# A change to a kernel

A Trainium2 kernel in raw Bass. Each change is traced through the code before it is run; then its result is given, and at the end why.

## The inputs

From the reference program:

~~~python
D_MODEL = 2048
BATCH = 1
SEQ = 256
DEPTH = 1
DEC_BATCH = 8
DEC_SEQ = 4
PAST_LEN = 1024
PAGE_SIZE = 128
MLSTM_HEADS = 8
MLSTM_DH = 128
MLSTM_W = MLSTM_HEADS * MLSTM_DH
MLSTM_CHUNK = 64
MOBA_HEADS = 8
MOBA_DH = 128
MOBA_W = MOBA_HEADS * MOBA_DH
MOBA_BLOCK = 256
MOBA_TOPK = 3
MOBA_QCHUNK = 32
N_MEM = 256
XATTN_HEADS = 4
XATTN_DH = 128
XATTN_W = XATTN_HEADS * XATTN_DH
D_FF = -(-8 * D_MODEL // (3 * 256)) * 256
NORM_EPS = 1e-6
IN_SPLITS = (MLSTM_W, MLSTM_W, MLSTM_W, MLSTM_W, 2 * MLSTM_HEADS, MOBA_W, MOBA_W, MOBA_W, D_MODEL, D_MODEL)
IN_WIDTH = sum(IN_SPLITS)
IN_OFFSETS = tuple(sum(IN_SPLITS[:i + 1]) for i in range(len(IN_SPLITS) - 1))
kernel_name = 'hybrid_mlstm_moba_xattn_decode_step'
~~~

The reference program's inputs, by name, type and shape:

~~~text
x_prompt: float32 [1, 256, 2048]
x_sample: float32 [8, 4, 2048]
cache_k: float32 [1, 80, 128, 8, 128]
cache_v: float32 [1, 80, 128, 8, 128]
cache_mem_k: float32 [1, 8, 256, 4, 128]
cache_mem_v: float32 [1, 8, 256, 4, 128]
state_C: float32 [1, 8, 8, 128, 128]
state_n: float32 [1, 8, 8, 128]
state_m: float32 [1, 8, 8]
page_table: int32 [8, 8]
mem_prompt: float32 [1, 256, 2048]
norm_mix: float32 [1, 2048]
w_in: float32 [1, 2048, 11280]
b_if: float32 [1, 16]
mh_gain: float32 [1, 1024]
w_proj_m: float32 [1, 1024, 2048]
w_proj_a: float32 [1, 1024, 2048]
w_out: float32 [1, 2048, 2048]
norm_xattn: float32 [1, 2048]
norm_mem: float32 [1, 2048]
w_xq: float32 [1, 2048, 512]
w_xk: float32 [1, 2048, 512]
w_xv: float32 [1, 2048, 512]
w_xo: float32 [1, 512, 2048]
norm_ffn: float32 [1, 2048]
w_ffn_gate: float32 [1, 2048, 5632]
w_ffn_up: float32 [1, 2048, 5632]
w_ffn_down: float32 [1, 5632, 2048]
norm_final: float32 [2048]
~~~

## The kernel

This version passes the check below. Parts that the changes do not touch are left out, as marked.

~~~python
import numpy as np
import concourse.bass as bass
from concourse import mybir
from contextlib import ExitStack
F32 = mybir.dt.float32
F32R = mybir.dt.float32r
I32 = mybir.dt.int32
ACT = mybir.ActivationFunctionType
ALU = mybir.AluOpType
AX = mybir.AxisListType.X
ds = bass.ds
P = 128
D = 2048
KT = D // P
TP, NB, TS = 256, 8, 4
NS = NB * TS
NT = TP + NS
# ... lines 18 to 22 left out
MEM = 256
# ... lines 24 to 27 left out
EPS = 1e-6
# ... lines 29 to 41 left out
def constants():
    at = np.arange(P)
# ... lines 44 to 79 left out
class Phase:
# ... lines 81 to 93 left out
    def slot(self, u):
        return self.slots[u]
# ... lines 96 to 103 left out
    def conv(self, i, c):
        return i * self.convs + (self.conv0 + c)
    def half(self, c):
        return (self.conv0 + c) % 2
    def bank(self, t):
        return (self.tile0 + t) % 2
    def evacs(self, i, t):
        return i * (self.tiles // 2) + (self.tile0 + t) // 2
def wait(eng, sem, value):
    if not (isinstance(value, int) and value <= 0):
        eng.wait_ge(sem, value)
# ... lines 115 to 129 left out
    def run(self, ins):
        ins.then_inc(self.sem, 1)
        self.k += 1
    def sync(self):
        self.eng.wait_ge(self.sem, self.i * self.per + (self.base + self.k))
def build(nc, a, o):
# ... lines 136 to 146 left out
    p_wo = Phase(plan, 4, [two] * 2, 4, 4)
# ... lines 148 to 153 left out
    p_up, p_dn = [], []
# ... lines 155 to 158 left out
    with ctx:
        arena_at = (nc.sbuf_base + 31) // 32 * 32
        top = [arena_at]
        def at(name, shape, offset, dt=F32):
            return nc.alloc_sbuf_tensor_at(name, shape, dt, offset=offset)
        def put(name, shape, dt=F32):
            off = top[0]
            n = 4 * int(np.prod(shape[1:]))
            top[0] = off + (n + 31) // 32 * 32
            assert top[0] <= nc.sbuf_usable_end, (name, top[0])
            return at(name, shape, off, dt)
# ... lines 170 to 172 left out
        wh = [put(f"w_hi{s}", [P, KT, P], F32R) for s in range(2)]
        wl = [put(f"w_lo{s}", [P, KT, P], F32R) for s in range(2)]
        xT_at = top[0]
        xT = put("xT", [P, KT, NT])
        xn_at = top[0]
        xh, xl = put("xn_hi", [P, KT, NT], F32R), put("xn_lo", [P, KT, NT], F32R)
# ... lines 179 to 181 left out
        ones = put("ones", [P, P])
# ... lines 183 to 195 left out
        xuh, xul = at("x_first_hi", [P, KT, NT], free0, F32R), at("x_first_lo", [P, KT, NT], xT_at, F32R)
        xs = at("x_with_gain", [P, KT, NT], xn_at + 4 * KT * NT)
        top[0] = ha0
        htmp = put("m_htmp", [P, 2, NT])
        gT = at("m_gT", [16, NT], ha0)
        arow = at("m_arow", [H, 2, NT], ha0)
# ... lines 202 to 207 left out
        noutS, noutP = put("m_noutS", [64, P]), put("m_noutP", [H, P])
        mq, mk, mv, mo = [put(f"m_{n}T", [P, 2, NT]) for n in "qkvo"]
# ... lines 210 to 216 stand in the diff
        gm, g, ng, wprev, emm, wend, den, rden, rd2, ss, sc = [put(f"m_s{n}", [P, 3, 2]) for n in range(11)]
        decay = put("m_decay", [P, 2, NB])
        gl8, qn8, wsel = put("m_gl8", [32, 2, NB]), put("m_qn8", [32, 2, NB]), put("m_wsel", [32, 2, NB])
        qn = put("m_qn", [32, 2])
        mqpad = at("m_qpad", [P, 2, NB * (NS + TS)], xT_at + 32 * NT)
        qc, tq = at("m_qc", [P, 2 * P], xT_at + 40 * NT), put("m_tq", [32, 2, P])
        cP = put("m_cP", [P, 2, P + 1])
        ntA = put("m_ntA", [P, 2, NB])
        top[0] = s0
        qs, ks = put("a_qs", [P, H, NS]), put("a_ks", [P, H, NS])
        Vs = put("a_Vs", [NS, H, P])
        aq, ak, av = [at(f"a_{n}T", [P, 2, NT], xT_at + 4 * 2 * NT * i) for i, n in enumerate("qkv")]
# ... lines 229 to 235 left out
        top[0] = s0 + 4 * (2 * H * NS + H * P)
# ... lines 237 to 239 left out
        top[0] = (top[0] + 31) // 32 * 32
        assert top[0] <= moba_p
        top[0] = moba_p
# ... lines 243 to 252 left out
        top[0] = s0 + 4 * KT * NT
# ... lines 254 to 256 left out
        top[0] = moba_end
# ... lines 258 to 263 left out
        top[0] = s0
        U2 = put("x_u", [P, KT, NT])
        ut = at("x_tmp", [P, NT], moba_end)
        top[0] = s0
        memT = put("c_memT", [P, KT, MEM])
        behind = top[0]
        top[0] = behind + 4 * XH * NT
        msum, msq = put("c_mem_sum", [P, MEM]), put("c_mem_sq", [P, 2, MEM])
        xsum, xsq2 = put("c_x_sum", [P, NT]), put("c_x_sq", [P, 2, NT])
        qms, qr, qu = [put(f"c_x_{n}", [P, NT]) for n in ("ms", "r", "u")]
        top[0] = free0
# ... lines 275 to 277 left out
        top[0] = s0
# ... lines 279 to 281 left out
        top[0] = xn_at
        xrow = put("c_rows", [P, 2, XH * DH])
        xP, xPT = put("c_P", [P, XH, 2, MEM]), put("c_PT", [P, XH, 2 * MEM])
        octx = put("c_ctx", [P, XH, NT])
        ctxh, ctxl = [at(f"c_ctx_{n}", [P, XH, NT], free0 + i * 4 * XH * NT, F32R) for i, n in enumerate(("hi", "lo"))]
        xmx, xsm = put("c_max", [P, XH, 2]), put("c_sum", [P, XH, 2])
        smx, ssm = put("c_smax", [P, 2]), put("c_ssum", [P, 2])
        assert top[0] <= xn_end
        top[0] = behind
        xq = put("c_qT", [P, XH, NT])
        xDP, xPTs = put("c_Ps", [P, 2, MEM]), put("c_PTs", [P, 4, P])
        xqpad = put("c_qpad", [P, NB, XH * (NS + TS)])
        top[0] = free0
# ... lines 295 to 301 stand in the diff
        ytile = put("y_tile", [P, 2, NT])
        yss, yms, yr, yu = put("y_ss", [P, 3, 8]), put("y_ms", [P, 3]), put("y_r", [P, 3]), put("y_u", [P, 3])
        assert top[0] <= xn_end
        B = [ctx.enter_context(nc.psum_tensor(f"bank{b}", [P, 512], F32)) for b in range(8)]
        G = B[0:2]
# ... lines 307 to 309 left out
        def sems(prefix, names):
            return [sem(prefix + n) for n in names.split()]
        const_in, ones_set, params_in, outs = sems("", "const_in ones_set params_in small_outputs_stored")
        landed = [sem(f"raw_landed{s}") for s in range(RING)]
        slot_read = [sem(f"slot_read{s}") for s in range(RING)]
# ... lines 315 to 322 stand in the diff
        dch, ach, pch = sems("", "dve_order act_order pool_order")
        g_step = sem("gate_step_done")
        g_t, g_tok, g_abs, g_lf, g_cum, g_a, g_aT, g_aTs = range(1, 9)
        (m_mem, m_zero, m_arow, m_s1, m_g, m_em, m_w, m_ktr, m_kc, m_gl, m_gls, m_we, m_sw, m_s2, m_swt, m_kw,
         m_vx, m_s3, m_hs, m_sq, m_ms, m_sc, m_hsr, m_s4, m_tmp, m_hi, m_lo, m_cadd, m_cp, m_cdec, m_c0in, m_c0s,
         m_cps, m_vtr, m_vc, m_n, m_nt, m_no) = sems("m_", "buffers_set m0_zeroed arow scores g_ready em_ready "
            "w_ready k_transposed k_copied glast_psum glast_exponents wend_ready sw_ready sw_transposed swt_copied "
            "kw_ready vexp_ready numerators numerators_copied squares meansq rstd h_scaled "
            "h_transposed tmp_ready h_hi h_lo c_added cp_ready c_decayed c_in c_stored cp_stored v_transposed v_copied "
            "n_ready n_transposed n_out_ready")
        (a_s1, a_x, a_p, a_pn, a_ptr, a_ptc, a_pv, a_tmp, a_hi, a_lo, a_ktr, a_kc, a_vtr, a_vc, a_ks, a_vs, a_vcp, a_qs) = sems(
            "a_", "scores x_ready p_ready p_scaled p_transposed pt_copied pv tmp_ready h_hi h_lo k_transposed k_copied "
            "v_transposed v_copied k_stored v_stored v_sample_copied q_sample_copied")
        (d_tab, d_pg, d_q, d_step, d_l, d_rl, d_ptr, d_ptc, d_pv, d_va, d_ht, d_h,
         d_hi, d_lo) = sems("d_", "table_in pages_in q_ready step_of_batch_done "
            "p_summed rsum_ready p_transposed pt_copied pv h_rows h_transposed h_ready h_hi h_lo")
        mem_in = sem("c_memory_in")
        x_u, x_uhi, x_ulo, x_back = sems("x_", "u_ready u_hi u_lo loaded_again")
        kv_landed = [sem(f"pages_landed{r}") for r in range(4)]
        kv_read = [sem(f"pages_read{q}") for q in range(2)]
        pm_landed, pm_read = sems("pm_", "landed read")
        landed.append(pm_landed)
        slot_read.append(pm_read)
        (c_kvt, c_kvc, c_out, c_step, c_pv, c_sc, c_st, c_rows, c_sstep, c_spv, c_ctx, c_chi, c_clo, c_xo) = sems("c_",
            "kv_transposed kv_copied kv_stored prompt_step_done pv s_scores_done s_h_rows s_h_transposed sample_step_done "
# ... lines 348 to 354 stand in the diff
        d_sc, d_sm, d_p, D_STEPS = 1, 2, 3, 3
        block = ctx.enter_context(nc.Block())
# ... lines 357 to 359 left out
        def src256(s, j):
            return raw[s][:].rearrange("p (k c) -> p k c", c=256)[:, :, j * P:(j + 1) * P]
        def like(half, src):
            k, c = src.shape[1:]
            return half[:].rearrange("p k c -> p (k c)")[:, 0:k * c].rearrange("p (k c) -> p k c", c=c)
# ... lines 365 to 376 left out
        def _(sp):
            def x_load(c):
                sp.dma_start(xT[:, 4 * c:4 * c + 4, :], a["x"][:, 4 * c:4 * c + 4, :]).then_inc(x_in[c], 16)
# ... lines 380 to 478 left out
            sp.wait_ge(x_ulo, 4)
# ... lines 480 to 510 left out
        def _(gp):
            pc = Chain(gp, pch)
            nc.gpsimd.memset(ones[:], 1.0).then_inc(ones_set, 1)
# ... lines 514 to 534 left out
            gp.dma_start(n0T[:], a["state_n"]).then_inc(params_in, 16)
            gp.dma_start(bif[:], a["b_if"].rearrange("l (k a) -> (l k) a", a=1)).then_inc(params_in, 16)
# ... lines 537 to 555 stand in the diff
            with gp.Fori(0, 3) as i:
                update(i)
# ... lines 558 to 595 left out
            with gp.Fori(0, 8) as i:
                hold(gp, x_u, i * 2 + 3)
                gp.dma_start(xT[:, ds(i * 2, 2), :], a["x"][:, ds(i * 2, 2), :]).then_inc(x_back, 16)
            def squares(total, sq, src, m):
                pc.run(nc.gpsimd.tensor_tensor(sq[:, m % 2, :] if m else total[:], src[:, m, :], src[:, m, :], ALU.mult))
                if m:
                    pc.sync()
                    pc.run(nc.gpsimd.tensor_tensor(total[:], total[:], sq[:, m % 2, :], ALU.add))
            gp.wait_ge(mem_in, 16)
            for m in range(KT):
                squares(msum, msq, memT, m)
            pc.sync()
            nc.gpsimd.engine_nop().then_inc(sq_ready, 1)
            for m in range(KT):
                gp.wait_ge(evac_done[p_wo.bank(m % 4)], p_wo.evacs(m // 4, m % 4) + 1)
                squares(xsum, xsq2, xT, m)
            pc.sync()
            nc.gpsimd.engine_nop().then_inc(sq_ready, 1)
            for n, st, name in ((2, mKt, "mem_k_prompt"), (4, mVt, "mem_v_prompt")):
# ... lines 615 to 623 stand in the diff
            gp.dma_start(gbc[:], a["norm_final"].partition_broadcast(P)).then_inc(y_gain, 16)
            gp.wait_ge(c_out, 64)
# ... lines 626 to 631 left out
        def _(act):
            ac = Chain(act, ach)
            def hi(ph, i, u, c, src):
                act.wait_ge(landed[ph.slot(u)], ph.landed(i, u))
                wait(act, gemm_done, ph.conv(i, c - 1))
                nc.scalar.activation(like(wh[ph.half(c)], src), src, ACT.Copy).then_inc(hi_ready, 1)
            act.dma_start(gains[:], a["gains"]).then_inc(gains_in, 16)
            act.wait_ge(ones_set, 1)
            nc.scalar.activation(xub[:, 0:P], ones[:], ACT.Square)
            act.wait_ge(gains_in, 16)
            for c in range(4):
# ... lines 643 to 645 left out
                last.then_inc(x0_hi, 1)
                nc.scalar.activation(xs[:, 4 * c:4 * c + 4, :], xT[:, 4 * c:4 * c + 4, :], ACT.Square).then_inc(x0_sq, 1)
# ... lines 648 to 650 left out
            def gates_out():
                act.wait_ge(gemm_done, 1)
                nc.scalar.activation(gT[:], G[0][0:16, 0:NT], ACT.Copy).then_inc(evac_done[0], 1)
            def x_root():
                act.wait_ge(ms_ready, 1)
                nc.scalar.activation(xub[:], xmsb[:], ACT.Ln).then_inc(ln_ready, 1)
                act.wait_ge(ln_ready, 1)
                nc.scalar.activation(xrb[:], xub[:], ACT.Exp, scale=-0.5).then_inc(r_ready, 1)
            def x_hi(c):
                act.wait_ge(x0_r, c + 1)
                nc.scalar.activation(xh[:, 4 * c:4 * c + 4, :], xs[:, 4 * c:4 * c + 4, :], ACT.Copy).then_inc(x0_fhi, 1)
            def gates_log():
# ... lines 663 to 665 left out
                ac.run(nc.scalar.activation(lf[:], lf[:], ACT.Exp, scale=-1.0))
                ac.sync()
# ... lines 668 to 676 stand in the diff
                    gates_log()
            def mo_evac(i, t):
                u, hh = t // 2, t % 2
                act.wait_ge(gemm_done, p_mo.conv(i, t + 1))
                src = G[p_mo.bank(t)]
                nc.scalar.activation((av, aq, ak)[u][:, hh, :], src[:, 0:NT], ACT.Copy,
                                     scale=SCALE if u == 1 else 1.0).then_inc(evac_done[p_mo.bank(t)], 1)
            def ml_evac(i, t):
                u, hh = t // 2, t % 2
                act.wait_ge(gemm_done, p_ml.conv(i, t + 1))
                src = G[p_ml.bank(t)][:, 0:NT]
# ... lines 688 to 691 left out
                ins.then_inc(evac_done[p_ml.bank(t)], 1)
            def ml_attn(p, j):
# ... lines 694 to 716 left out
                if j == 3:
                    act.wait_ge(m_hs, p + 1)
                    nc.scalar.activation(sqb, hs[:, :, :, 0:P], ACT.Square).then_inc(m_sq, 1)
# ... lines 720 to 806 left out
            def gate_evac(ph, i, t, dst=None):
                act.wait_ge(gemm_done, ph.conv(i, t + 1))
                nc.scalar.activation(sg[:, t:t + 1, :] if dst is None else dst, G[ph.bank(t)][:, 0:NT].unsqueeze(1), ACT.Exp, scale=-1.0).then_inc(evac_done[ph.bank(t)], 1)
            def pm_hi(b, j):
                act.wait_ge(pm_landed, b * 16 + 16)
                wait(act, gemm_done, p_gm.conv(b, 1 + j))
                nc.scalar.activation(like(wh[p_gm.half(2 + j)], pm_src(j)), pm_src(j), ACT.Copy).then_inc(hi_ready, 1)
# ... lines 814 to 882 left out
            for q in range(4):
                act.wait_ge(x_u, 4 * q + 5)
                a_copy(xh[:, 4 * q:4 * q + 4, :], U2[:, 4 * q:4 * q + 4, :]).then_inc(x_uhi, 1)
# ... lines 886 to 894 left out
            def root(q, ms, u, r):
                act.wait_ge(ms_ready, q)
                nc.scalar.activation(u[:], ms[:], ACT.Ln).then_inc(ln_ready, 1)
                act.wait_ge(ln_ready, q)
                nc.scalar.activation(r[:], u[:], ACT.Exp, scale=-0.5).then_inc(r_ready, 1)
            def tile_hi(ph, j):
                hi(ph, 0, j // 2, j, src256(ph.slot(j // 2), j % 2))
            def q_hi(c):
                for j in range(4):
                    act.wait_ge(evac_done[p_wo.bank(j)], p_wo.evacs(c, j) + 1)
# ... lines 905 to 952 left out
            hi(p_xo, 0, 0, 0, xo_src(0))
            for q in range(2):
                act.wait_ge(c_ctx, 2 + q)
                a_copy(ctxh[:, 2 * q:2 * q + 2, :], octx[:, 2 * q:2 * q + 2, :]).then_inc(c_chi, 1)
            def xg_hi(c):
# ... lines 958 to 973 stand in the diff
                nc.scalar.activation(fe[:, t, :], fg[:, t, :], ACT.Exp, scale=-1.0).then_inc(f_e, 1)
            def up_hi(f, i):
                act.wait_ge(f_a, i * 2 + (2 + f * FH))
                a_copy(fah[:, ds(i * 2, 2), :], fa[:]).then_inc(f_hi, 1)
            def up_body(f, i, first):
                for j in range(4):
                    if j > 1 or f or not first:
                        hi(p_up[f], i, j // 2, j, src256(p_up[f].slot(j // 2), j % 2))
                    if j == 2 and not first:
# ... lines 983 to 990 stand in the diff
                    hi(p_dn[f], i, j // 2, j, src256(p_dn[f].slot(j // 2), j % 2)[:, 0:FU])
# ... lines 992 to 999 left out
            def y_square(i):
                wait(act, y_sq, i)
# ... lines 1002 to 1026 left out
        def _(dve):
            dc = Chain(dve, dch)
            def lo(ph, i, u, c, src):
                dve.wait_ge(hi_ready, ph.conv(i, c + 1))
                nc.vector.tensor_tensor(like(wl[ph.half(c)], src), src, like(wh[ph.half(c)], src).bitcast(F32),
                                        ALU.subtract).then_inc(slot_read[ph.slot(u)], 1)
            dve.wait_ge(gains_in, 16)
            for c in range(4):
                dve.wait_ge(x_in[c], 16)
                dve.wait_ge(x0_hi, c + 1)
                dve.wait_ge(x0_sq, c + 1)
                for k in range(4 * c, 4 * c + 4):
                    last = nc.vector.scalar_tensor_tensor(xul[:, k, :], xT[:, k, :], gains[:, k:k + 1], xuh[:, k, :].bitcast(F32),
                                                          ALU.mult, ALU.subtract)
                last.then_inc(x0_lo, 1)
# ... lines 1042 to 1055 stand in the diff
                dve.wait_ge(x0_fhi, c + 1)
                dve.wait_ge(x0_r, c + 1)
                at_ = slice(4 * c, 4 * c + 4)
# ... lines 1059 to 1067 stand in the diff
                    dc.sync()
                    dc.run(nc.vector.tensor_tensor(xub[:], xub[:], xmsb[:], ALU.mult))
                    dc.sync()
                    dc.run(nc.vector.tensor_scalar(xub[:], xub[:], -0.5, 1.5, ALU.mult, ALU.add))
                    dc.sync()
                    dc.run(nc.vector.tensor_tensor(xrb[:], xrb[:], xub[:], ALU.mult))
                    dc.sync()
                    dve.wait_ge(evac_done[0], 1)
                    dc.run(nc.vector.tensor_tensor(gT[:], gT[:], xrb[0:16], ALU.mult))
                    dc.sync()
                    dve.wait_ge(params_in, PARAMS)
                    nc.vector.tensor_scalar(gT[:], gT[:], bif[:], None, ALU.add).then_inc(x0_g, 1)
                    x_scale(0)
                if j == 3:
                    by_r(mv, (0, 1)).then_inc(x0_v, 1)
# ... lines 1083 to 1117 left out
            def ml_arow(p):
                dve.wait_ge(m_mem, 2)
                for hh in range(2):
                    dve.wait_ge(evac_done[p_ml.bank(2 + hh)], p_ml.evacs(p, 2 + hh) + 1)
# ... lines 1122 to 1128 left out
            def c_add(p, hh):
                dve.wait_ge(m_cdec, 2 * p + hh + 1)
                for q in range(2):
                    half = C0[:, hh, 4 * q:4 * q + 4, :].rearrange("p b v -> p (b v)")
                    last = nc.vector.tensor_tensor(half, half, B[4 + q][:, :], ALU.add)
                last.then_inc(m_cadd, 1)
            def ml_attn(p, j):
# ... lines 1136 to 1169 left out
                if j == 2:
# ... lines 1171 to 1184 left out
                    dve.wait_ge(evac_done[p_ml.bank(7)], p_ml.evacs(p, 7) + 1)
                    dve.wait_ge(evac_done[p_ml.bank(6)], p_ml.evacs(p, 6) + 1)
# ... lines 1187 to 1191 left out
                if j == 3:
# ... lines 1193 to 1213 left out
                    nc.vector.tensor_scalar(ss[:], ss[:], 1.0 / DH, EPS, ALU.mult, ALU.add).then_inc(m_ms, 1)
# ... lines 1215 to 1440 left out
            def pa_tail(i, j):
                dve.wait_ge(gemm_done, p_pa.conv(i, 1 + j))
                dve.wait_ge(x_u, i * 4 + (j + 1))
                dc.run(nc.vector.tensor_tensor(ut[:], G[p_pa.bank(j)][:, 0:NT].unsqueeze(1), gates[:, ds(i * 4 + j, 1), :], ALU.mult))
                nc.vector.engine_nop().then_inc(evac_done[p_pa.bank(j)], 1)
                dc.sync()
                nc.vector.tensor_tensor(U2[:, ds(i * 4 + j, 1), :], U[:, ds(i * 4 + j, 1), :], ut[:], ALU.add).then_inc(x_u, 1)
# ... lines 1448 to 1460 left out
            def u_lo(q):
                dve.wait_ge(x_uhi, q + 1)
                nc.vector.tensor_tensor(xl[:, 4 * q:4 * q + 4, :], U2[:, 4 * q:4 * q + 4, :], xh[:, 4 * q:4 * q + 4, :].bitcast(F32),
                                        ALU.subtract).then_inc(x_ulo, 1)
# ... lines 1465 to 1471 left out
            def add_to_x(ph, i, t, conv, m):
                dve.wait_ge(gemm_done, ph.conv(i, conv + 1))
                nc.vector.tensor_tensor(xT[:, m, :], xT[:, m, :], G[ph.bank(t)][:, 0:NT].unsqueeze(1), ALU.add).then_inc(evac_done[ph.bank(t)], 1)
# ... lines 1475 to 1486 left out
            def g_lo(dst, src, gain, high, n, c):
# ... lines 1488 to 1491 left out
                last.then_inc(xn_ready, 1)
            def mean(q, ms, n):
                dve.wait_ge(sq_used, q)
                nc.vector.tensor_scalar(ms[:], B[2][:, 0:n], 1.0 / D, EPS, ALU.mult, ALU.add).then_inc(ms_ready, 1)
            def newton(q, ms, u, r):
                dve.wait_ge(r_ready, q)
                dve.wait_ge(ms_ready, q)
                dc.run(nc.vector.tensor_tensor(u[:], r[:], r[:], ALU.mult))
                dc.sync()
                dc.run(nc.vector.tensor_tensor(u[:], u[:], ms[:], ALU.mult))
                dc.sync()
                dc.run(nc.vector.tensor_scalar(u[:], u[:], -0.5, 1.5, ALU.mult, ALU.add))
                dc.sync()
                dc.run(nc.vector.tensor_tensor(r[:], r[:], u[:], ALU.mult))
                dc.sync()
            def tile_lo(ph, j):
                lo(ph, 0, j // 2, j, src256(ph.slot(j // 2), j % 2))
            def kv_evac(ph, dst, t):
                dve.wait_ge(gemm_done, ph.conv(0, t + 1))
                nc.vector.tensor_tensor(dst[:, t, :], G[ph.bank(t)][:, 0:MEM], mr[:], ALU.mult).then_inc(evac_done[ph.bank(t)], 1)
            def q_evac(t):
                dve.wait_ge(gemm_done, p_xq.conv(0, t + 1))
                nc.vector.scalar_tensor_tensor(xq[:, t, :], G[p_xq.bank(t)][:, 0:NT], SCALE, qr[:], ALU.mult, ALU.mult).then_inc(evac_done[p_xq.bank(t)], 1)
# ... lines 1515 to 1545 left out
            for t in (2, 3):
                dve.wait_ge(evac_done[p_xq.bank(t)], p_xq.evacs(0, t) + 1)
# ... lines 1548 to 1583 left out
            nc.vector.tensor_tensor(xDP[:], xDP[:], ssm[:].unsqueeze(2).broadcast_to([P, 2, MEM]), ALU.mult).then_inc(c_sstep, 1)
# ... lines 1585 to 1595 left out
                                                 B[4 + u][:, h * P:(h + 1) * P].rearrange("p (b c) -> p b c", c=NS)[:, :, h * TS:(h + 1) * TS])
            last.then_inc(c_ctx, 1)
# ... lines 1598 to 1604 stand in the diff
            def xo_add(c):
                for m in range(4):
                    if m < 3:
                        dve.wait_ge(c_xm, 3 * c + m + 1)
                    else:
                        dve.wait_ge(gemm_done, p_xo.conv(0, c + 1))
                    nc.vector.tensor_tensor(xT[:, 4 * c + m, :], xT[:, 4 * c + m, :], B[4 * (c % 2) + m][:, 0:NT], ALU.add).then_inc(c_xo, 1)
            def xg_lo(c):
# ... lines 1613 to 1629 stand in the diff
                nc.vector.engine_nop().then_inc(evac_done[p_up[f].bank(t)], 1)
            def up_sig(f, i, t):
                dve.wait_ge(f_e, i * 2 + (t + 1 + f * FH))
                dc.run(nc.vector.tensor_scalar(fe[:, t, :], fe[:, t, :], 1.0, None, ALU.add))
                dc.sync()
                dc.run(nc.vector.reciprocal(fe[:, t, :], fe[:, t, :]))
                dc.sync()
                dc.run(nc.vector.tensor_tensor(fg[:, t, :], fg[:, t, :], fe[:, t, :], ALU.mult))
                dc.sync()
                dc.run(nc.vector.tensor_tensor(fg[:, t, :], fg[:, t, :], fr[:], ALU.mult))
                dc.sync()
            def up_mul(f, i, t):
                dve.wait_ge(gemm_done, p_up[f].conv(i, t + 3))
                nc.vector.tensor_tensor(fa[:, t, :], fg[:, t, :], G[p_up[f].bank(t + 2)][:, 0:NT], ALU.mult).then_inc(f_a, 1)
                nc.vector.engine_nop().then_inc(evac_done[p_up[f].bank(t + 2)], 1)
            def up_lo(f, i):
                dve.wait_ge(f_hi, i + (1 + f * (FH // 2)))
                nc.vector.tensor_tensor(fal[:, ds(i * 2, 2), :], fa[:], fah[:, ds(i * 2, 2), :].bitcast(F32), ALU.subtract).then_inc(f_lo, 1)
            def up_body(f, i, first):
                for j in range(4):
                    if j < 2 and not first:
                        up_mul(f, i - 1, j)
                    if j >= 2:
                        up_scale(f, i, j - 2)
                    if not first or j > (0 if f else 1):
                        lo(p_up[f], i, j // 2, j, src256(p_up[f].slot(j // 2), j % 2))
                    if j >= 2:
                        up_sig(f, i, j - 2)
                    if j == 2 and not first:
# ... lines 1659 to 1666 stand in the diff
                dc.end(FH // 2 - 1)
                ph = p_dn[f]
                up_mul(f, FH // 2 - 1, 0)
                lo(ph, 0, 0, 0, src256(ph.slot(0), 0)[:, 0:FU])
                up_mul(f, FH // 2 - 1, 1)
                up_lo(f, FH // 2 - 1)
                def dn_body(i, first):
                    for j in range(4):
                        if j or not first:
                            lo(ph, i, j // 2, j, src256(ph.slot(j // 2), j % 2)[:, 0:FU])
                        if j < 2 and not first:
# ... lines 1678 to 1685 left out
                dve.wait_ge(f_lo, (f + 1) * (FH // 2))
            def y_tile(i, j):
                dve.wait_ge(gemm_done, ph.conv(i, j + 3))
                wait(dve, y_t, i)
                nc.vector.tensor_tensor(ytile[:, j:j + 1, :], xT[:, ds(i * 2 + j, 1), :], G[ph.bank(j + 2)][:, 0:NT].unsqueeze(1),
                                        ALU.add).then_inc(y_x, 1)
                nc.vector.engine_nop().then_inc(evac_done[ph.bank(j + 2)], 1)
# ... lines 1693 to 1705 left out
            dve.wait_ge(gemm_done, ph.conv(0, 0))
# ... lines 1707 to 1718 left out
            nc.vector.tensor_scalar(yms[:], yms[:], 1.0 / D, EPS, ALU.mult, ALU.add).then_inc(y_step, 1)
# ... lines 1720 to 1735 left out
        def _(pe):
            mm = nc.tensor.matmul
            def tile(ph, i, u, c, t, n=NT, x_sem=None, x0=0, x=None):
                tile_hi(ph, i, u, c, t, n, x_sem, x0, x)
                tile_lo(ph, i, u, c, t, n, x)
            def tile_hi(ph, i, u, c, t, n=NT, x_sem=None, x0=0, x=None):
                half, bank = ph.half(c), ph.bank(t)
                rh, rl = x or (xh, xl)
                out = G[bank][:, 0:n]
                pe.wait_ge(hi_ready, ph.conv(i, c + 1))
                wait(pe, evac_done[bank], ph.evacs(i, t))
                for k in range(KT):
                    if x_sem and k % 4 == 0:
                        pe.wait_ge(x_sem, x0 + k // 4 + 1)
                    mm(out, wh[half][:, k, :], rh[:, k, 0:n], start=k == 0, stop=False)
                    mm(out, wh[half][:, k, :], rl[:, k, 0:n], start=False, stop=False)
            def tile_lo(ph, i, u, c, t, n=NT, x=None):
                s, half, out = ph.slot(u), ph.half(c), G[ph.bank(t)][:, 0:n]
                rh = (x or (xh, xl))[0]
                pe.wait_ge(slot_read[s], ph.reads(i, u, c % 2 + 1))
                for k in range(KT):
                    last = mm(out, wl[half][:, k, :], rh[:, k, 0:n], start=False, stop=k == KT - 1)
                last.then_inc(gemm_done, 1)
            def one(out, lhsT, rhs, start=True, stop=True):
                return mm(out, lhsT, rhs, start=start, stop=stop)
            def tr(out, src):
                n = src.shape[0]
                return nc.tensor.transpose(out, src, ident[0:n, 0:n])
# ... lines 1764 to 1782 stand in the diff
                if j == 2:
                    pe.wait_ge(x0_g, 1)
# ... lines 1785 to 1788 left out
                if j == 4:
                    pe.wait_ge(g_step, g_lf)
                    one(B[2][:, 48:56], K["tri"], lf[:, 0, :])
                    one(B[2][:, 56:64], ones[:], lf[:, 0, :], stop=False)
# ... lines 1793 to 1808 left out
            def ml_attn(p, j):
                if j == 0:
                    pe.wait_ge(evac_done[p_ml.bank(5)], p_ml.evacs(p, 5) + 1)
                    pe.wait_ge(evac_done[p_ml.bank(4)], p_ml.evacs(p, 4) + 1)
# ... lines 1813 to 1827 left out
                if j == 1:
# ... lines 1829 to 1832 left out
                    one(B[4][:, 4:20], ones[0:32, :], gl8[:].rearrange("p h b -> p (h b)")).then_inc(m_gl, 1)
# ... lines 1834 to 1873 left out
            def ml_body(i, gemm, attn):
                for j in range(8):
# ... lines 1876 to 1881 left out
                    elif gemm and j >= 6:
                        tile(p_ml, 0, j // 2, j, j, x_sem=x0_flo)
# ... lines 1884 to 1887 left out
                    if gemm and j == 4:
                        pe.wait_ge(evac_done[p_ml.bank(0)], p_ml.evacs(i, 0) + 1)
                        pe.wait_ge(evac_done[p_ml.bank(1)], p_ml.evacs(i, 1) + 1)
                        pe.wait_ge(x0_v, 1)
# ... lines 1892 to 1900 left out
            def mo_attn(p, j):
                if j == 1:
                    pe.wait_ge(evac_done[p_mo.bank(0)], p_mo.evacs(p, 0) + 1)
                    pe.wait_ge(evac_done[p_mo.bank(1)], p_mo.evacs(p, 1) + 1)
                    rows((B[4], B[5]), av, 0).then_inc(a_vtr, 1)
                if j == 2:
                    pe.wait_ge(evac_done[p_mo.bank(4)], p_mo.evacs(p, 4) + 1)
                    pe.wait_ge(evac_done[p_mo.bank(5)], p_mo.evacs(p, 5) + 1)
# ... lines 1909 to 1947 left out
            pe.wait_ge(evac_done[p_mo.bank(5)], p_mo.evacs(3, 5) + 1)
            pe.wait_ge(a_kc, 4)
            def half_tile(ph, i, c, rh, rl, read, at_least):
                half, out, bank = ph.half(c), G[ph.bank(c)][:, 0:NT], ph.bank(c)
                pe.wait_ge(hi_ready, ph.conv(i, 1 + c))
                wait(pe, evac_done[bank], ph.evacs(i, c))
# ... lines 1954 to 1959 left out
                last.then_inc(gemm_done, 1)
# ... lines 1961 to 2041 left out
                    half_tile(p_pa, i, j, hah, hal, slot_read[s], p_pa.reads(i, j // 2, j % 2 + 1))
# ... lines 2043 to 2064 stand in the diff
                for j in range(4):
                    tile(p_wo, i, j // 2, j, j)
            def spread(q, total, n):
                pe.wait_ge(sq_ready, q)
                mm(B[2][:, 0:n], ones[:], total[:], start=True, stop=True).then_inc(sq_used, 1)
            def evacuated(ph, ts):
                for t in ts:
                    pe.wait_ge(evac_done[ph.bank(t)], ph.evacs(0, t) + 1)
# ... lines 2073 to 2077 left out
            def mem_tile(ph, j, x_sem=None):
                tile(ph, 0, j // 2, j, j, n=MEM, x_sem=x_sem, x0=4, x=(mxh, mxl))
# ... lines 2080 to 2091 stand in the diff
                    pe.wait_ge(ms_ready, 3)
                    evacuated(p_mk, (2, 3))
# ... lines 2094 to 2097 left out
            for h in range(XH):
                for r in range(2):
                    last = one(B[2 + h][:, r * MEM:(r + 1) * MEM], xq[:, h, r * P:(r + 1) * P], mkT[:, h, :])
# ... lines 2101 to 2145 left out
            for h in range(XH):
                for m in range(2):
                    last = one(B[6 + h // 2][:, (h % 2) * TP:(h % 2 + 1) * TP], mVt[:, m, h * P:(h + 1) * P], xPT[:, h, m * MEM:(m + 1) * MEM],
                               start=m == 0, stop=m == 1)
                if h % 2:
                    last.then_inc(c_pv, 1)
# ... lines 2152 to 2159 stand in the diff
                for k in range(XH):
# ... lines 2161 to 2166 stand in the diff
                pe.wait_ge(slot_read[p_xo.slot(c // 2)], p_xo.reads(0, c // 2, c % 2 + 1))
                for m in range(4):
# ... lines 2169 to 2182 stand in the diff
                ph = p_dn[f]
                def dn_tile(i, j, first):
                    u, t, half = j // 2, j % 2, ph.half(j)
                    if first and j % 2 == 0:
                        pe.wait_ge(f_lo, f * (FH // 2) + (FU // 2 + 1, FH // 2)[u])
                    pe.wait_ge(hi_ready, ph.conv(i, j + 1))
                    if u == 0:
                        pe.wait_ge(evac_done[ph.bank(t)], ph.evacs(i, t))
                    out = G[ph.bank(t)][:, 0:NT]
# ... lines 2192 to 2199 left out
                    last.then_inc(gemm_done, 1)
# ... lines 2201 to 2206 left out
            def y_transpose(i):
                pe.wait_ge(y_x, 2 * i + 2)
                wait(pe, y_ev, 3 * i)
                wait(pe, y_sq, i)
# ... lines 2211 to 2264 left out
~~~

## The check

Each version is built for the chip and then run in the instruction-level simulator with its race detector on. The run must end, and the outputs must be finite and agree with the reference within bounds. A version can fail by a data race, a semaphore race, a deadlock, NaN or inf, wrong values, a read of memory that it has not written, or a refusal by the build. The simulator fills memory that was never written with NaN and refuses most reads of bytes that still belong to an earlier tile.

## Change 1, to the kernel above

~~~diff
--- before.py
+++ after.py
@@ -210,7 +210,7 @@
         mK, mV = put("m_Ktok", [P, 3, 2, P]), put("m_Vtok", [P, 3, 2, P + 1])
         C0 = put("m_C0", [P, 2, NB, P])
         vexp = put("m_vexp", [32, NB, P])
-        xrb, xmsb, xub, xsqs = [at(f"x_{n}", [P, NT], top[0] + 4 * NT * q) for q, n in enumerate(("r", "ms", "u_", "sq_sum"))]
+        xrb, xmsb, xub = [at(f"x_{n}", [P, NT], top[0] + 4 * NT * q) for q, n in enumerate(("r", "ms", "u_"))]
         X, swt = put("m_X", [P, 2, 416]), put("m_SwT", [P, 2, 416])
         hs = put("m_hs", [P, 3, 2, P + 1])
         kw = put("m_kw", [P, 2, 2, P])
@@ -295,7 +295,7 @@
         fah, fal = put("f_hi", [P, FH, NT], F32R), put("f_lo", [P, FH, NT], F32R)
         fg, fe, fa = [put(f"f_{n}", [P, 2, NT]) for n in ("g", "e", "a")]
         fr, fms, fu, fsum = [put(f"f_{n}", [P, NT]) for n in ("r", "ms", "u", "sum")]
-        fsq = put("f_sq", [P, 2, NT])
+        fsq = put("f_sq", [P, 4, NT])
         assert top[0] <= nc.sbuf_usable_end
         top[0] = xn_at
         yout, gbc = put("y_tok", [P, 3, D]), put("y_gain", [P, D])
@@ -315,8 +315,8 @@
         hi_ready, gemm_done = sems("", "hi_ready gemm_done")
         evac_done = [sem(f"evac_done{b}") for b in range(2)]
         x_in = [sem(f"x_chunk_in{c}") for c in range(4)]
-        x0_hi, x0_sq, x0_lo, x0_sum, x0_r, x0_fhi, x0_flo, x0_g, x0_v, gains_in = sems(
-            "x0_", "first_hi squares first_lo first_sum scaled hi lo gates_scaled v_scaled gains_in")
+        x0_hi, x0_sq, x0_lo, x0_r, x0_fhi, x0_flo, x0_g, x0_v, gains_in = sems(
+            "x0_", "first_hi squares first_lo scaled hi lo gates_scaled v_scaled gains_in")
         sq_ready, sq_used, ms_ready, ln_ready, r_ready, nh_ready, xn_ready = sems(
             "norm_", "squares_summed sum_spread ms_ready ln_ready r_ready hi_ready xn_ready")
         c_exp, c_xm = sems("c_", "exponents_of_head xo_tile_done")
@@ -348,7 +348,7 @@
             "s_pv ctx_ready ctx_hi ctx_lo xo_added")
         c_s, c_x, c_pn, c_ptr, c_ptc = range(1, 6)
         c_sx, c_sp, c_spn, c_spt, c_spc = range(1, 6)
-        f_a, f_hi, f_lo, f_g, f_e = sems("f_", "a_ready hi lo gate_scaled gate_exponents")
+        f_a, f_hi, f_lo, f_g, f_e, f_sqs, f_squ = sems("f_", "a_ready hi lo gate_scaled gate_exponents squares squares_added")
         y_gain, y_x, y_t, y_ev, y_sq, y_step, y_dve, y_act, y_out = sems("y_",
             "gain_in tile_ready tile_transposed tile_copied tile_squared step_done rows_by_dve rows_by_act stored")
         y_ms, y_ln, y_r0, y_r = range(1, 5)
@@ -537,19 +537,7 @@
             gp.dma_start(m0bc[:], a["state_m"].rearrange("l b h -> (l b h)").partition_broadcast(P)).then_inc(params_in, 16)
             gp.wait_ge(m_zero, 1)
             gp.dma_start(m0tok[0:NS, 2, :], a["m0_rows"]).then_inc(params_in, 16)
-            for c in range(1, 4):
-                gp.wait_ge(x0_sq, c + 1)
-                pc.run(nc.gpsimd.tensor_tensor(xs[:, 0:4, :], xs[:, 0:4, :], xs[:, 4 * c:4 * c + 4, :], ALU.add))
-                pc.sync()
-            pc.run(nc.gpsimd.tensor_tensor(xs[:, 0:2, :], xs[:, 0:2, :], xs[:, 2:4, :], ALU.add))
-            pc.sync()
-            pc.run(nc.gpsimd.tensor_tensor(xsqs[:], xs[:, 0, :], xs[:, 1, :], ALU.add))
-            pc.sync()
-            nc.gpsimd.engine_nop().then_inc(sq_ready, 1)
-            for c in range(4):
-                gp.wait_ge(x0_lo, c + 1)
-                at_ = slice(4 * c, 4 * c + 4)
-                nc.gpsimd.tensor_tensor(xs[:, at_, :], xuh[:, at_, :].bitcast(F32), xul[:, at_, :].bitcast(F32), ALU.add).then_inc(x0_sum, 1)
+            gp.wait_ge(x0_lo, 4)
             load_c(0)
             gp.wait_ge(gemm_done, p_ml.conv(0, 6))
             nc.gpsimd.memset(mqpad[:], 0.0).then_inc(m_mem, 1)
@@ -615,9 +603,14 @@
                 gp.wait_ge(c_kvc, n)
                 for t in range(2):
                     gp.dma_start(o[name][0, 0, t * P:(t + 1) * P].rearrange("t h d -> t (h d)"), st[:, t, :]).then_inc(c_out, 16)
-            for m in range(KT):
-                gp.wait_ge(c_xo, m + 1)
-                squares(fsum, fsq, xT, m)
+            gp.wait_ge(f_sqs, 2)
+            pc.run(nc.gpsimd.tensor_tensor(fsum[:], fsq[:, 0, :], fsq[:, 1, :], ALU.add))
+            nc.gpsimd.engine_nop().then_inc(f_squ, 2)
+            for m in range(2, KT):
+                gp.wait_ge(f_sqs, m + 1)
+                pc.sync()
+                pc.run(nc.gpsimd.tensor_tensor(fsum[:], fsum[:], fsq[:, m % 4, :], ALU.add))
+                nc.gpsimd.engine_nop().then_inc(f_squ, 1)
             pc.sync()
             nc.gpsimd.engine_nop().then_inc(sq_ready, 1)
             gp.wait_ge(gemm_done, p_dn[1].conv(0, 0))
@@ -668,9 +661,8 @@
                 nc.scalar.activation(lf[:], lf[:], ACT.Ln, bias=1.0).then_inc(g_step, 1)
             def first_step(j):
                 if j == 0:
+                    x_root()
                     gates_out()
-                if j == 1:
-                    x_root()
                 if 3 <= j < 7:
                     x_hi(j - 3)
                 if j == 4:
@@ -958,16 +950,21 @@
                 for k in range(4 * c, 4 * c + 4):
                     act.wait_ge(c_xo, k + 1)
                     g_hi(xh, xT, 48, k)
+            def xg_square(c):
+                for k in range(4 * c, 4 * c + 4):
+                    wait(act, f_squ, k - 3)
+                    nc.scalar.activation(fsq[:, k % 4, :], xT[:, k, :], ACT.Square).then_inc(f_sqs, 1)
             for j in range(1, 5):
                 if j < 4:
                     hi(p_xo, 0, j // 2, j, xo_src(j))
                 if j >= 2:
                     xg_hi(j - 2)
+                    xg_square(j - 2)
             hi(p_up[0], 0, 0, 0, src256(p_up[0].slot(0), 0))
+            hi(p_up[0], 0, 0, 1, src256(p_up[0].slot(0), 1))
             xg_hi(3)
+            xg_square(3)
             act.wait_ge(c_out, 64)
-            hi(p_up[0], 0, 0, 1, src256(p_up[0].slot(0), 1))
-            root(4, fms, fu, fr)
             def up_evac(f, i, t):
                 ph = p_up[f]
                 act.wait_ge(f_g, i * 2 + (t + 1 + f * FH))
@@ -983,8 +980,14 @@
                         up_hi(f, i - 1)
                     if j >= 2:
                         up_evac(f, i, j - 2)
+            for j in range(2, 4):
+                hi(p_up[0], 0, 1, j, src256(p_up[0].slot(1), j % 2))
+            root(4, fms, fu, fr)
+            for t in range(2):
+                up_evac(0, 0, t)
             for f in range(2):
-                up_body(f, 0, True)
+                if f:
+                    up_body(f, 0, True)
                 with act.Fori(1, FH // 2) as i:
                     up_body(f, i, False)
                 def dn_hi(i, j):
@@ -1042,14 +1045,18 @@
                 if c == 1:
                     lo(p_gate, 0, 0, 0, gate_src)
             nc.vector.engine_nop().then_inc(xn_ready, 4)
+            dve.wait_ge(sq_used, 1)
+            nc.vector.tensor_scalar(xmsb[:], B[2][:, 0:NT], 1.0 / D, EPS, ALU.mult, ALU.add).then_inc(ms_ready, 1)
             lo(p_ml, 0, 0, 0, src256(p_ml.slot(0), 0))
             dve.wait_ge(const_in, 16)
             def by_r(buf, ts):
                 for t in ts:
                     dve.wait_ge(evac_done[p_ml.bank(t)], p_ml.evacs(0, t) + 1)
                 return nc.vector.tensor_tensor(buf[:], buf[:], xrb[:].unsqueeze(1).broadcast_to([P, 2, NT]), ALU.mult)
+            def x_sum(c):
+                at_ = slice(4 * c, 4 * c + 4)
+                dc.run(nc.vector.tensor_tensor(xs[:, at_, :], xuh[:, at_, :].bitcast(F32), xul[:, at_, :].bitcast(F32), ALU.add))
             def x_scale(c):
-                dve.wait_ge(x0_sum, c + 1)
                 at_ = slice(4 * c, 4 * c + 4)
                 nc.vector.tensor_tensor(xs[:, at_, :], xs[:, at_, :], xrb[:].unsqueeze(1).broadcast_to([P, 4, NT]), ALU.mult).then_inc(x0_r, 1)
             def x_lo(c):
@@ -1059,9 +1066,10 @@
                 nc.vector.tensor_tensor(xl[:, at_, :], xs[:, at_, :], xh[:, at_, :].bitcast(F32), ALU.subtract).then_inc(x0_flo, 1)
             def first_step(j):
                 if j == 1:
-                    dve.wait_ge(sq_used, 1)
-                    nc.vector.tensor_scalar(xmsb[:], B[2][:, 0:NT], 1.0 / D, EPS, ALU.mult, ALU.add).then_inc(ms_ready, 1)
+                    for c in range(4):
+                        x_sum(c)
                 if j == 2:
+                    dc.sync()
                     dve.wait_ge(r_ready, 1)
                     dve.wait_ge(ms_ready, 1)
                     dc.run(nc.vector.tensor_tensor(xub[:], xrb[:], xrb[:], ALU.mult))
@@ -1598,7 +1606,6 @@
             for q in range(2):
                 dve.wait_ge(c_pv, q + 1)
                 nc.vector.tensor_copy(octx[:, 2 * q:2 * q + 2, 0:TP], B[6 + q][:].rearrange("p (h c) -> p h c", c=TP)).then_inc(c_ctx, 1)
-            for q in range(2):
                 dve.wait_ge(c_chi, q + 1)
                 nc.vector.tensor_tensor(ctxl[:, 2 * q:2 * q + 2, :], octx[:, 2 * q:2 * q + 2, :],
                                         ctxh[:, 2 * q:2 * q + 2, :].bitcast(F32), ALU.subtract).then_inc(c_clo, 1)
@@ -1613,17 +1620,15 @@
                 dve.wait_ge(c_xo, 4 * c + 4)
                 g_lo(xl, xT, 48, xh, 2 * KT, c)
             for j in range(6):
+                if j >= 2:
+                    xo_add(j - 2)
                 if j < 4:
                     lo(p_xo, 0, j // 2, j, xo_src(j))
                 if j >= 2:
-                    xo_add(j - 2)
                     xg_lo(j - 2)
-                if j == 4:
-                    lo(p_up[0], 0, 0, 0, src256(p_up[0].slot(0), 0))
+            lo(p_up[0], 0, 0, 0, src256(p_up[0].slot(0), 0))
             dve.wait_ge(c_out, 64)
             lo(p_up[0], 0, 0, 1, src256(p_up[0].slot(0), 1))
-            mean(4, fms, NT)
-            newton(4, fms, fu, fr)
             def up_scale(f, i, t):
                 dve.wait_ge(gemm_done, p_up[f].conv(i, t + 1))
                 nc.vector.tensor_tensor(fg[:, t, :], G[p_up[f].bank(t)][:, 0:NT], fr[:], ALU.mult).then_inc(f_g, 1)
@@ -1659,8 +1664,24 @@
                         up_lo(f, i - 1)
                 if not first:
                     dve.wait_ge(f_lo, i + f * (FH // 2))
+            def first_out(t):
+                dve.wait_ge(gemm_done, p_up[0].conv(0, t + 1))
+                nc.vector.tensor_copy(fg[:, t, :], G[p_up[0].bank(t)][:, 0:NT]).then_inc(evac_done[p_up[0].bank(t)], 1)
+            def first_scale(t):
+                dve.wait_ge(evac_done[p_up[0].bank(t)], p_up[0].evacs(0, t) + 1)
+                nc.vector.tensor_tensor(fg[:, t, :], fg[:, t, :], fr[:], ALU.mult).then_inc(f_g, 1)
+            first_out(0)
+            first_out(1)
+            lo(p_up[0], 0, 1, 2, src256(p_up[0].slot(1), 0))
+            mean(4, fms, NT)
+            lo(p_up[0], 0, 1, 3, src256(p_up[0].slot(1), 1))
+            newton(4, fms, fu, fr)
+            for t in range(2):
+                first_scale(t)
+                up_sig(0, 0, t)
             for f in range(2):
-                up_body(f, 0, True)
+                if f:
+                    up_body(f, 0, True)
                 with dve.Fori(1, FH // 2) as i:
                     dc.loop(i - 1, 8)
                     up_body(f, i, False)
@@ -1764,19 +1785,22 @@
             gate_out = G[p_gate.bank(0)][0:2 * H, 0:NT]
             gate_wh, gate_wl = like(wh[p_gate.half(0)], gate_src), like(wl[p_gate.half(0)], gate_src)
             pe.wait_ge(hi_ready, 1)
-            for k in range(KT):
-                if k % 4 == 0:
-                    pe.wait_ge(x0_lo, k // 4 + 1)
-                mm(gate_out, gate_wh[:, k, :], xuh[:, k, :], start=k == 0, stop=False)
-                mm(gate_out, gate_wh[:, k, :], xul[:, k, :], start=False, stop=False)
+            pe.wait_ge(ones_set, 1)
+            for c in range(4):
+                pe.wait_ge(x0_sq, c + 1)
+                for k in range(4 * c, 4 * c + 4):
+                    last = mm(B[2][:, 0:NT], ones[:], xs[:, k, :], start=k == 0, stop=k == KT - 1)
+                if c == 3:
+                    last.then_inc(sq_used, 1)
+                pe.wait_ge(x0_lo, c + 1)
+                for k in range(4 * c, 4 * c + 4):
+                    mm(gate_out, gate_wh[:, k, :], xuh[:, k, :], start=k == 0, stop=False)
+                    mm(gate_out, gate_wh[:, k, :], xul[:, k, :], start=False, stop=False)
             pe.wait_ge(slot_read[p_gate.slot(0)], 1)
             for k in range(KT):
                 last = mm(gate_out, gate_wl[:, k, :], xuh[:, k, :], start=False, stop=k == KT - 1)
             last.then_inc(gemm_done, 1)
             tile_hi(p_ml, 0, 0, 0, 0, x=(xuh, xul))
-            pe.wait_ge(ones_set, 1)
-            pe.wait_ge(sq_ready, 1)
-            mm(B[2][:, 0:NT], ones[:], xsqs[:], start=True, stop=True).then_inc(sq_used, 1)
             tile_lo(p_ml, 0, 0, 0, 0, x=(xuh, xul))
             pe.wait_ge(const_in, 16)
             def first_step(j):
@@ -2043,22 +2067,23 @@
             pa_body(0)
             with pe.Fori(1, 4) as i:
                 pa_body(i)
-            wo_out = [G[p_wo.bank(j)][:, 0:NT] for j in range(2)]
-            wo_half = [p_wo.half(j) for j in range(2)]
-            def wo_chunks(j, q):
-                if not j:
-                    pe.wait_ge(x_ulo, q + 1)
-                for k in range(4 * q, 4 * q + 4):
-                    mm(wo_out[j], wh[wo_half[j]][:, k, :], xh[:, k, :], start=k == 0, stop=False)
-                    mm(wo_out[j], wh[wo_half[j]][:, k, :], xl[:, k, :], start=False, stop=False)
-            for j in range(2):
-                pe.wait_ge(hi_ready, p_wo.conv(0, j + 1))
-                pe.wait_ge(evac_done[p_wo.bank(j)], p_wo.evacs(0, j))
-                for q in range(3):
-                    wo_chunks(j, q)
-            for j in range(2):
-                wo_chunks(j, 3)
-                tile_lo(p_wo, 0, 0, j, j)
+            def first_pair(ph, x_sem, x0):
+                out, half = [G[ph.bank(j)][:, 0:NT] for j in range(2)], [ph.half(j) for j in range(2)]
+                def chunk(j, q):
+                    if not j:
+                        pe.wait_ge(x_sem, x0 + q + 1)
+                    for k in range(4 * q, 4 * q + 4):
+                        mm(out[j], wh[half[j]][:, k, :], xh[:, k, :], start=k == 0, stop=False)
+                        mm(out[j], wh[half[j]][:, k, :], xl[:, k, :], start=False, stop=False)
+                for j in range(2):
+                    pe.wait_ge(hi_ready, ph.conv(0, j + 1))
+                    wait(pe, evac_done[ph.bank(j)], ph.evacs(0, j))
+                    for q in range(3):
+                        chunk(j, q)
+                for j in range(2):
+                    chunk(j, 3)
+                    tile_lo(ph, 0, 0, j, j)
+            first_pair(p_wo, x_ulo, 0)
             for j in range(2, 4):
                 tile(p_wo, 0, j // 2, j, j)
             for i in range(1, 3):
@@ -2080,12 +2105,12 @@
             for j in range(4):
                 tile(p_wo, 3, j // 2, j, j)
                 if j == 0:
-                    spread(2, msum, MEM)
+                    spread(1, msum, MEM)
             for j in range(4):
                 mem_tile(p_mk, j, None if j else xn_ready)
                 if j == 1:
                     pe.wait_ge(ms_ready, 2)
-                    spread(3, xsum, NT)
+                    spread(2, xsum, NT)
             for j in range(4):
                 tile(p_xq, 0, j // 2, j, j, x_sem=None if j else xn_ready, x0=8)
                 if j == 0:
@@ -2152,8 +2177,6 @@
             for c in range(4):
                 half = p_xo.half(c)
                 pe.wait_ge(hi_ready, p_xo.conv(0, c + 1))
-                if c >= 2:
-                    pe.wait_ge(c_xo, 4 * (c - 1))
                 if c == 1:
                     pe.wait_ge(c_ctx, 3)
                 wv = [w[half][:].rearrange("p k c -> p (k c)").rearrange("p (k c) -> p k c", c=512) for w in (wh, wl)]
@@ -2161,6 +2184,8 @@
                     if c == 0 and k % 2 == 0:
                         pe.wait_ge(c_clo, k // 2 + 1)
                     for m in range(4):
+                        if c >= 2 and k == 0:
+                            pe.wait_ge(c_xo, 4 * (c - 2) + m + 1)
                         out, cols = B[4 * (c % 2) + m][:, 0:NT], slice(m * P, (m + 1) * P)
                         mm(out, wv[0][:, k, cols], ctxh[:, k, :], start=k == 0, stop=False)
                         mm(out, wv[0][:, k, cols], ctxl[:, k, :], start=False, stop=False)
@@ -2169,14 +2194,15 @@
                     for k in range(XH):
                         last = mm(B[4 * (c % 2) + m][:, 0:NT], wv[1][:, k, m * P:(m + 1) * P], ctxh[:, k, :], start=False, stop=k == XH - 1)
                     last.then_inc(c_xm if m < 3 else gemm_done, 1)
-            pe.wait_ge(c_xo, 12)
+            pe.wait_ge(c_xo, 10)
             for f in range(2):
                 if f:
                     pe.wait_ge(evac_done[0], p_up[1].evacs(0, p_up[1].tile0 % 2))
-                for j in range(4):
-                    tile(p_up[f], 0, j // 2, j, j, x_sem=None if j or f else xn_ready, x0=12)
-                    if not j and not f:
-                        spread(4, fsum, NT)
+                if not f:
+                    first_pair(p_up[0], xn_ready, 12)
+                    spread(3, fsum, NT)
+                for j in range(0 if f else 2, 4):
+                    tile(p_up[f], 0, j // 2, j, j)
                 with pe.Fori(1, FH // 2) as i:
                     for j in range(4):
                         tile(p_up[f], i, j // 2, j, j)
~~~

### Trace

**Step 1. Hunks in order.**
- `xsqs` is removed; `xrb, xmsb, xub` keep their offsets.
- `fsq` grows from 2 to 4 slots, +2·288·4 = 2304 bytes.
- `x0_sum` goes; `f_sqs, f_squ` are added.
- Pool loses the opening sums; `gp.wait_ge(x0_lo, 4)` stays before `load_c(0)`.
- Pool's last squares become adds over `fsq[:, m % 4]`.
- ACT runs `x_root()` before `gates_out()`.
- ACT gains `xg_square`; both first `p_up[0]` halves precede `xg_hi(3)`; `root(4)` moves after `hi` of tiles 2, 3.
- DVE forms `xmsb` early and takes `x_sum`.
- DVE interleaves `ctxl` with the copies, moves `xo_add` before `lo`, and splits the first up step into `first_out`/`first_scale`.
- PE sums squares in B[2] inside the gate loop, renumbers `spread`, and changes the `c_xo` waits and the first up pair.

**Step 2. The sum of squares on PE.** Are bytes and bank legal? `ones` and `xs` are both F32, 128 contraction rows and 288 columns: 1152 bytes of one 2 KiB bank. The group starts at k=0 and stops at k=15; the interleaved gate group is in G[0]=B[0]. The Trainium skill's page on PSUM makes `first_mm` clear only its own bank, so neither group disturbs the other. `pe.wait_ge(x0_sq, c + 1)` covers ACT's writes and `ones_set` covers Pool's. The next printed B[2] use, at j=4, follows `x0_g`, which DVE raises after reading B[2].

**Step 3. Can the opening deadlock?** ACT now blocks on `ms_ready` 1 before evacuating the gates. That needs `sq_used` 1, which needs `x0_sq` 4 and `x0_lo` 3. ACT and DVE post those in their chunk loops, before this point. DVE's gate `lo` needs an earlier ACT `hi`; nothing needs `gates_out`. The cycle does not exist. Bank 0 is not rewritten meanwhile, since a tile there waits for `evac_done[0]`.

**Step 4. `x_sum` on DVE.** It overwrites `xs`. Have PE's reads ended? `sq_used` hangs on the k=15 matmul, and DVE waited for it before `xmsb`; matmuls complete in order. WAR is closed. `xuh` came from ACT through `x0_hi`.

`xul` is DVE's own earlier output, so issue order alone is not enough: the VectorE page warns that the DRAIN does not make a same-engine read-after-write safe. `sq_used` follows `pe.wait_ge(x0_lo, 3)`, so it proves chunks 0 to 2. Chunk 3's `x0_lo` 4 is waited only after that increment. What covers `x_sum(3)`? `lo(p_ml, 0, 0, 1, ...)` would: it needs ACT's `hi` of tile 1, which waits `gemm_done` >= `p_ml.conv(0, 0)` = 1, the gate product, issued after `x0_lo` 4. Whether that `lo` stands before `first_step(1)` is in left-out lines. Physically the gap is long: the nop, the `xmsb` op and `lo(p_ml,0,0,0)` intervene, and the same page says one intervening DVE op removes the stale read. This place stays open only toward the detector.

**Step 5. After `x_sum`.** Four `dc.run`s, then `dc.sync()` at j=2 before `x_scale(0)` reads `xs`; that replaces `x0_sum`. Could Pool overwrite `xul` early with `mqpad`? Its memset waits `gemm_done` >= `p_ml.conv(0, 6)`, which needs tile 5's `lo`, issued by DVE after that sync. Ordered. `load_c` writes C0; its body is left out.

**Step 6. Norm counters.** `sq_ready` is now 1 (mem), 2 (x), 3 (final), and the calls are `spread(1)`, `spread(2)`, `spread(3)`. `sq_used` is 1 from the gate loop, then 2, 3, 4, so `mean(4)` matches. `ms_ready`, `ln_ready`, `r_ready` still reach 4 at `root(4)`.

**Step 7. The `fsq` ring.** ACT at k=0..3 skips the wait; k=4 needs `f_squ` 1, k=5 needs 2, k=15 needs 12. Pool posts 2 after m=0,1, then 3 after m=2 (slot 2), up to 16. For k=6, slot 2, the wait is 3: exactly the add of m=2. `f_sqs` m+1 guards every read.

Does the nop follow the add's reads without `pc.sync()`? The GPSIMD page says a core starts the next instruction only when its own share is finished, and completion needs all eight cores. An engine nop completing therefore implies each core left the add; only a read has to be over. `fsum` itself is synced before each next add and before `sq_ready`. Pool operands are SBUF only. ACT reads `xT[:, k, :]` after `xg_hi` waited `c_xo` k+1.

**Step 8. Space.** +2304 bytes before `assert top[0] <= nc.sbuf_usable_end`. `free0`, the raw ring and the constants are in left-out lines, so no total can be formed. ACT writes the new slots before its `c_out` 64; the kv staging address is also unseen.

**Step 9. Output projection.** q=0: copy raises `c_ctx` to 2 (samples gave 1), ACT answers `c_chi` 1, DVE subtracts; q=1 uses 3 and 2. ACT waits `2 + q`, so there is no cycle, and `c_chi` also proves DVE's `octx` write.
PE at c=2 waits `c_xo` 1..4 for B[0..3], at c=3 5..8 for B[4..7], each before that bank's first matmul. `pe.wait_ge(c_xo, 10)` proves c=2's adds of B[0] and B[1], the only G banks. B[2] is reused by `spread(3)`; `sq_ready` 3 implies 16 squares and hence `c_xo` 16.

**Step 10. Progress there.** DVE j=2: `xo_add(0)` needs tile 0, whose `lo` was at j=0. ACT `hi` 2 needs `gemm_done` of tile 0 only, `hi` 3 tile 1. ACT's `hi` of up tile 1 needs all four xo products; c=3 needs `xo_add(1)` and `lo` 3, both DVE j=3, and `xg_lo(1)` there needs ACT's earlier `xg_hi(1)`. It advances.

**Step 11. First up step.** `first_pair(p_up[0], xn_ready, 12)` waits 13..16, posted by `xg_lo(0..3)`, then `tile_lo` for DVE's `lo` 0 and 1. `first_out(t)` frees banks 0/1; tiles 2, 3 wait those. ACT's `hi` 2, 3 wait tiles 0, 1 only, so `root(4)` is reached; DVE's `mean(4)` precedes `lo` 3 and needs only PE's spread. `first_scale` waits `evac_done`, its own copy's completion, and `newton` ends in `dc.sync()`. `f_g` goes 1, 2, `f_e` 1, 2; eight chained ops replace eight in `up_body(0,0,True)`, and the loop counts hold.

**Step 12. Weighing.** No printed line yields a certain fault. The riskiest new access is `x_sum(3)` reading `xul` chunk 3; the tile-1 `lo` through `gemm_done` 1 closes it if it stands first. Next is the unseen space total. The forecast is a pass, with a data race the likeliest alternative.

Verdict before the run: it passes the check (chance of passing: 72 in 100).

### Result

The version passed the check. It also gave the right result on a Trainium2 chip.

## Why change 1 passed

A near version deadlocked:

~~~text
DeadlockException: Deadlock detected!
simulate(): machine quiescent with 10 timeline(s) still parked — deadlock:
  Core 0: ACT waits for DVE, DVE waits for ACT.
  The program has branches, so an instruction said to be still to come may never run.
  Core 0: ACT is stuck at I-3239 (Activation, kernel.py:889): norm_ms_ready (Sem129) is 3 and must be >= 4. DVE I-5228 (TensorScalarPtr, kernel.py:1498) would add 1, but comes 1 instruction after I-5226, where DVE is stuck.
[cut]
~~~

From that version to this one:

~~~diff
--- before.py
+++ after.py
@@ -966,5 +966,4 @@
             xg_square(3)
             act.wait_ge(c_out, 64)
-            root(4, fms, fu, fr)
             def up_evac(f, i, t):
                 ph = p_up[f]
@@ -982,6 +981,12 @@
                     if j >= 2:
                         up_evac(f, i, j - 2)
+            for j in range(2, 4):
+                hi(p_up[0], 0, 1, j, src256(p_up[0].slot(1), j % 2))
+            root(4, fms, fu, fr)
+            for t in range(2):
+                up_evac(0, 0, t)
             for f in range(2):
-                up_body(f, 0, True)
+                if f:
+                    up_body(f, 0, True)
                 with act.Fori(1, FH // 2) as i:
                     up_body(f, i, False)
@@ -1629,13 +1634,4 @@
                 nc.vector.tensor_tensor(fg[:, t, :], G[p_up[f].bank(t)][:, 0:NT], fr[:], ALU.mult).then_inc(f_g, 1)
                 nc.vector.engine_nop().then_inc(evac_done[p_up[f].bank(t)], 1)
-            def first_out(t):
-                dve.wait_ge(gemm_done, p_up[0].conv(0, t + 1))
-                nc.vector.tensor_copy(fg[:, t, :], G[p_up[0].bank(t)][:, 0:NT]).then_inc(evac_done[p_up[0].bank(t)], 1)
-            def first_scale(t):
-                if not t:
-                    mean(4, fms, NT)
-                    newton(4, fms, fu, fr)
-                dve.wait_ge(evac_done[p_up[0].bank(t)], p_up[0].evacs(0, t) + 1)
-                nc.vector.tensor_tensor(fg[:, t, :], fg[:, t, :], fr[:], ALU.mult).then_inc(f_g, 1)
             def up_sig(f, i, t):
                 dve.wait_ge(f_e, i * 2 + (t + 1 + f * FH))
@@ -1659,10 +1655,8 @@
                     if j < 2 and not first:
                         up_mul(f, i - 1, j)
-                    if j >= 2 and not (first and not f):
+                    if j >= 2:
                         up_scale(f, i, j - 2)
                     if not first or j > (0 if f else 1):
                         lo(p_up[f], i, j // 2, j, src256(p_up[f].slot(j // 2), j % 2))
-                    if j >= 2 and first and not f:
-                        first_scale(j - 2)
                     if j >= 2:
                         up_sig(f, i, j - 2)
@@ -1671,8 +1665,22 @@
                 if not first:
                     dve.wait_ge(f_lo, i + f * (FH // 2))
+            def first_out(t):
+                dve.wait_ge(gemm_done, p_up[0].conv(0, t + 1))
+                nc.vector.tensor_copy(fg[:, t, :], G[p_up[0].bank(t)][:, 0:NT]).then_inc(evac_done[p_up[0].bank(t)], 1)
+            def first_scale(t):
+                dve.wait_ge(evac_done[p_up[0].bank(t)], p_up[0].evacs(0, t) + 1)
+                nc.vector.tensor_tensor(fg[:, t, :], fg[:, t, :], fr[:], ALU.mult).then_inc(f_g, 1)
+            first_out(0)
+            first_out(1)
+            lo(p_up[0], 0, 1, 2, src256(p_up[0].slot(1), 0))
+            mean(4, fms, NT)
+            lo(p_up[0], 0, 1, 3, src256(p_up[0].slot(1), 1))
+            newton(4, fms, fu, fr)
             for t in range(2):
-                first_out(t)
+                first_scale(t)
+                up_sig(0, 0, t)
             for f in range(2):
-                up_body(f, 0, True)
+                if f:
+                    up_body(f, 0, True)
                 with dve.Fori(1, FH // 2) as i:
                     dc.loop(i - 1, 8)
@@ -2193,8 +2201,7 @@
                 if not f:
                     first_pair(p_up[0], xn_ready, 12)
+                    spread(3, fsum, NT)
                 for j in range(0 if f else 2, 4):
                     tile(p_up[f], 0, j // 2, j, j)
-                    if not f and j == 2:
-                        spread(3, fsum, NT)
                 with pe.Fori(1, FH // 2) as i:
                     for j in range(4):
~~~

The easiest place to break was the first up step. `root(4, fms, fu, fr)` makes ACT wait for `ms_ready` 4, which DVE's `mean(4, fms, NT)` posts.

In the near version ACT ran `root(4)` before issuing the `hi` of up tiles 2 and 3. DVE ran `lo` of tile 2 before `first_scale(0)`, which held `mean(4)`, and `lo` waits `hi_ready`. The message shows ACT with `norm_ms_ready` at 3, and I-5228, which would raise it, one instruction after I-5226 where DVE is stuck. I-5226 is the tile-2 `lo`: it stands directly before `mean(4)`, and the message says that DVE waits for ACT, which posts `hi_ready`. The near version's PE also ran `spread(3)` only after tile 2, which needs that same `hi`.

Now `hi(p_up[0], 0, 1, j, ...)` for j=2, 3 precedes `root(4)`. Those halves wait `gemm_done` for tiles 0 and 1, which `first_pair` supplies without tile 2. DVE's order is `lo` 2, `mean(4)`, `lo` 3, `newton`, and PE runs `spread(3, fsum, NT)` directly after `first_pair`. `up_evac(0, 0, t)` follows `root`, so its wait for `f_g` comes after `r_ready` 4 is posted. Every wait looks back.

The rule, from the code and the message: each engine's stream is in order, so a wait must not need something placed behind it.

The trace in hindsight. Step 11 decided it, with its own count that up `hi` 2 and 3 wait only tiles 0 and 1; step 10's like count is of the output projection.

Step 3, "nothing needs `gates_out`", is false: DVE's `dve.wait_ge(evac_done[0], 1)` needs it, but after `r_ready` 1, so no cycle arises.

Step 11, "needs only PE's spread", is false: `mean(4)` also stands behind `lo` of tile 2, which needs ACT's `hi` 2. That is the link that closed the near version's cycle.

The other recounted numbers hold: 2304 bytes, `f_squ` 1 at k=4 and 12 at k=15, `sq_used` 4.

Steps 4, 5 and 8 rested on left-out lines. The pass settles the `x_sum(3)` order for the detector and the space; step 7's nop ordering was accepted too. The chip run shows right results, not freedom from every race.

To carry over. When a normalisation root is moved within the first step of a pipelined matmul phase, list each engine's stream in order and check that no `hi`, `lo` or spread needed by the awaited mean stands behind the wait for it.
